# A change to a kernel

A Trainium2 kernel in raw Bass. Each change is traced through the code before it is run; then its result is given, and at the end why.

## The inputs

From the reference program:

~~~python
D_MODEL = 1024
BATCH = 1
SEQ = 512
DEPTH = 2
RW_HEADS = 8
RW_HEAD_DIM = 64
RW_WIDTH = RW_HEADS * RW_HEAD_DIM
RW_DECAY_RANK = 64
RW_ICLR_RANK = 64
RW_GATE_RANK = 128
RW_COLS = 3 * RW_WIDTH + RW_DECAY_RANK + RW_ICLR_RANK + RW_GATE_RANK
RW_GN_EPS = 64e-5
RET_HEADS = 4
RET_QK_DIM = 64
RET_V_DIM = 128
RET_QK_WIDTH = RET_HEADS * RET_QK_DIM
RET_V_WIDTH = RET_HEADS * RET_V_DIM
RET_COLS = 2 * RET_QK_WIDTH + 2 * RET_V_WIDTH
RET_CHUNK = 128
ROPE_BASE = 10000.0
SG_GROUPS = 4
SG_CHUNK = 128
SG_WIDTH = 512
SG_GROUP_DIM = SG_WIDTH // SG_GROUPS
SG_COLS = 2 * SG_WIDTH
N_BRANCH = 3
BRANCH_WIDTH = 512
GATE_COLS = N_BRANCH * D_MODEL
IN_COLS = RW_COLS + RET_COLS + SG_COLS + GATE_COLS
D_FF = 2816
CONV_WIDTH = 3
EPS = 1e-6
DEPTH_2 = 1
MEM_LEN = 256
HEAD_DIM = 64
CONV_CH = D_MODEL // 4
ATTN_HEADS = (3 * D_MODEL // 4) // HEAD_DIM
ATTN_WIDTH = ATTN_HEADS * HEAD_DIM
MIX_WIDTH = CONV_CH + ATTN_WIDTH
IN_WIDTH = 2 * CONV_CH + 3 * ATTN_WIDTH
MEM_HEADS = 4
def setup_inputs(seed=0):
    out = dict(first_inputs(seed))
    for name, value in second_inputs(seed + 1).items():
        if name != "x":
            out[name + "_2"] = value
    return out
def setup_inputs(seed=0):
    import zlib
    import numpy as np
    out = dict(_drawn_inputs(seed))
    spreads = {}
    factors = {'rw_w_up': 8.0,
     'rw_a0': 2.961,
     'rw_k_k': 3.79,
     'rw_k_a': 2.928,
     'rw_lnx_g': 2.936,
     'sg_ln_g': 3.261,
     'sg_ln_b': 5.347,
     'conv_ln_g_2': 3.464,
     'conv_ln_b_2': 4.935,
     'conv_out_g_2': 4.209,
     'xattn_norm_g_2': 8.0,
     'mem_norm_g_2': 8.0,
     'b_group_2': 26.408,
     'b_router_2': 58.08,
     'final_norm_g_2': 7.918,
     'moe_norm_g_2': 8.0}
    for name, (base, spread) in spreads.items():
        noise = np.random.default_rng([zlib.crc32(name.encode()), seed]).standard_normal(out[name].shape)
        drawn = base * np.exp(spread * noise) if base else spread * noise
        out[name] = __import__('jax').numpy.asarray(drawn.astype(out[name].dtype))
    for name, factor in factors.items():
        out[name] = (out[name] * factor).astype(out[name].dtype)
    return out
~~~

## The kernel

This version passes the check below. Parts that the changes do not touch are left out, as marked.

~~~python
from contextlib import ExitStack
import numpy as np
import concourse.bass as bass
from concourse import mybir
F32 = mybir.dt.float32
F32R = mybir.dt.float32r
ALU = mybir.AluOpType
ACT = mybir.ActivationFunctionType
AX = mybir.AxisListType
P = 128
D = 1024
S = 512
KD = D // P
DEPTH = 2
RW_W = 512
RW_T = 14
PAIRS = RW_W // P
# ... lines 18 to 54 left out
class Chain:
    def __init__(self, eng, sem):
        self.eng, self.sem, self.n = eng, sem, 0
    def __call__(self, ins):
        self.n += 1
        ins.then_inc(self.sem, 1)
        self.eng.wait_ge(self.sem, self.n)
    def restart(self):
        self.eng.sem_clear(self.sem)
# ... lines 64 to 68 left out
def next_fetch(T, sync, which, s):
    sync.dma_start(T.w[:, s, 0:KD * 256], pick(T.dram["next_w"], which, s)).then_inc(T.sems["next"]["w_full"][s], 16)
# ... lines 71 to 75 left out
def sem_set(nc, ctx, prefix, names):
    named, every = {}, []
    for n in names.split():
# ... lines 79 to 82 left out
    return {"all": every, **named}
def rsqrt(act, sem, before, out, sums, scale, eps):
    act.activation(out, sums, ACT.Ln, bias=eps, scale=scale).then_inc(sem, 1)
# ... lines 86 to 92 stand in the diff
              "kk_squared kk_summed guarded kk_rooted rk_ready rk_summed rk_taken "
              "r_rooted h_scaled tables_scaled early_hi early_lo copied_hi copied_lo")
Z_JOBS, EARLY_JOBS = 4, 12
class FrontWork:
    def __init__(self, nc, T, homes):
        def at(home, skip, name, *shape, dt=F32):
            return over(nc, home + skip * 1024, "front_" + name, *shape, dt=dt)
        y_sg, y_rw, p, alpha, runs, beta, bonus, spare = homes
# ... lines 101 to 110 left out
        self.v, self.rows, self.wsT = at(beta, 0, "v", 4, S), at(bonus, 0, "rows", 2, S), at(bonus, 6, "wsT", S)
        self.mix_bias = at(spare, 12, "mix_bias", S)
        self.causal, self.sg_tmp = at(spare, 26, "causal", S), over(nc, T.w_home + KD * 256 * 4, "front_sg_tmp", 2, S)
        self.w, self.a = at(spare, 0, "w", PAIRS, S), at(y_rw, 0, "a", PAIRS, S)
        self.tmp, self.norm = at(spare, 8, "tmp", 2, S), at(spare, 22, "norm", 2, S)
        self.up, self.chunk_start = at(spare, 14, "up", RW_W), at(spare, 16, "chunk_start", S)
# ... lines 117 to 123 stand in the diff
    return n if n < RW_FIRST else (4, 0, 5, 1, 6, 2, 7, 3, 8, 9, 10, 11)[n - RW_FIRST]
def front_phase(nc, T, f, stale, weights, layer, R, homes, y_ret, y_sg):
    p, nxt = R.p, T.sems["next"]
    jobs, half = 2 * FRONT_CHUNKS, KD // 2
    col = lambda name, j: T.lc[:, LCOLS[name][0] + j:LCOLS[name][0] + j + 1]
    B = FrontWork(nc, T, homes)
# ... lines 130 to 134 left out
    with ExitStack() as ctx:
        def part(name, *shape, dt=F32):
            return ctx.enter_context(nc.sbuf_tensor(f"front_{name}", [P, *shape], dt))
        w_hi, w_lo = part("w_hi", 2, KD, P, dt=F32R), part("w_lo", 2, KD, P, dt=F32R)
# ... lines 139 to 141 left out
        def raw(c, t):
            s = c % 2
            if token_chunk(c):
                return T.w[:, s, t * half * 256:(t + 1) * half * 256].rearrange("p (k c) -> p k c", k=half)
            return T.w[:, s, 0:KD * 256].rearrange("p (k c) -> p k c", k=KD)[:, :, t * P:t * P + P]
        def split(w, c, t):
# ... lines 148 to 153 stand in the diff
        def _(sync):
            clear(sync, stale)
            sync.dma_start(B.cossin[:, :, :], T.dram["ret_cossin"]).then_inc(f["ret_loaded"], 16)
# ... lines 157 to 159 left out
                f["sg_loaded"], 16)
            sync.dma_start(B.causal[:, :], T.dram["causal"]).then_inc(f["sg_loaded"], 16)
            sync.dma_start(B.rows[:, :, :].rearrange("p a b -> p (a b)"),
# ... lines 163 to 169 stand in the diff
                    sync.dma_start(B.up[:, :], R.up()[:, 0, :]).then_inc(f["prep_loaded"], 16)
                    sync.dma_start(B.chunk_start[:, :], T.dram["chunk_start"]).then_inc(f["prep_loaded"], 16)
                    sync.dma_start(B.mix_bias[:, :], T.dram["sg_rows"][ds(layer, 1), 2 * S:3 * S].to_broadcast(
                        [P, S])).then_inc(f["prep_loaded"], 16)
        @block.gpsimd
        def _(pool):
            def low(n):
                c, t = n // 2, n % 2
                pool.wait_ge(f["w_hi"], n + 1)
                nc.gpsimd.tensor_tensor(split(w_lo, c, t), raw(c, t), split(w_hi, c, t).bitcast(F32),
                                        ALU.subtract).then_inc(f["w_lo"], 1)
            def scale_tokens(m):
                pool.wait_ge(f["centred"], m + 1)
                nc.gpsimd.tensor_tensor(v[:, m, :], v[:, m, :], B.rows[:, 0, :], ALU.mult).then_inc(f["scaled"], 1)
                pool.wait_ge(f["scaled"], m + 1)
                nc.gpsimd.tensor_tensor(v[:, m, :], v[:, m, :], B.rows[:, 1, :], ALU.add).then_inc(f["normed"], 1)
            def grow(j):
                pool.wait_ge(f["run_ready"], 2 * j + 2)
                pool.wait_ge(f["rk_ready"], j + 1)
                nc.gpsimd.tensor_tensor(p[:, 4 + j, :], p[:, 4 + j, :], B.w[:, j, :], ALU.mult)
# ... lines 190 to 201 stand in the diff
                c, t = n // 2, n % 2
                pe.wait_ge(f["w_hi"], n + 1)
                hi, lo = split(w_hi, c, t), split(w_lo, c, t)
# ... lines 205 to 208 left out
                for m in range(4):
                    bank = T.ps[m // 2][:, (m % 2) * 256:(m % 2) * 256 + 256]
                    if t == 0 and m % 2 == 0:
# ... lines 212 to 218 stand in the diff
                                                  stop=t == 1 and m % 2 == 1 and k == half - 1 and w is lo)
                    if t == 1 and m == 1:
                        mm.then_inc(f["half"], 1)
                mm.then_inc(f["done"], 1)
            def feature_job(n):
                c, t = n // 2, n % 2
                pe.wait_ge(f["took"][t], c)
# ... lines 226 to 228 left out
                    pe.wait_ge(f["copied_hi"], KD)
                    pe.wait_ge(f["copied_lo"], KD)
                for k in range(KD):
# ... lines 232 to 238 stand in the diff
            def rotate(t):
                if t == 0:
                    pe.wait_ge(f["ret_loaded"], 48)
                pe.wait_ge(f["took"][t % 2], t // 2 + 1)
# ... lines 243 to 252 left out
            def values(h):
                if h == 0:
                    for t in range(2):
                        pe.wait_ge(f["took"][t], 4)
# ... lines 257 to 264 left out
            def squares(h):
                pe.wait_ge(f["mean_ready"], 1)
# ... lines 267 to 290 left out
            def sum_kk(j):
                if j:
                    pe.wait_ge(f["guarded"], j)
                else:
                    pe.wait_ge(f["decay_ready"], PAIRS)
                    pe.wait_ge(f["rate_ready"], PAIRS)
# ... lines 297 to 305 left out
            for n in range(jobs):
# ... lines 307 to 329 left out
        def _(act):
            def high(n):
                c, t = n // 2, n % 2
                if c < 2:
                    act.wait_ge(nxt["w_full"][c], 16)
                else:
                    act.wait_ge(f["w_full"][c % 2], 16 * (c // 2))
                nc.scalar.copy(split(w_hi, c, t), raw(c, t)).then_inc(f["w_hi"], 1)
# ... lines 338 to 356 left out
            def take(n):
# ... lines 358 to 362 left out
                if n >= U_FIRST:
                    return nc.scalar.activation(u[:, n - U_FIRST, :], bank, ACT.Gelu)
# ... lines 365 to 385 left out
            def grow(j):
                act.wait_ge(f["scanned"], j + 1)
                nc.scalar.activation(R.runs[:, j, :, 1:C + 1], by_chunk(B.w[:, j, :]), ACT.Exp,
                                     scale=-DECAY).then_inc(f["run_ready"], 1)
                nc.scalar.activation(B.w[:, j, :], B.w[:, j, :], ACT.Exp, scale=DECAY).then_inc(f["run_ready"], 1)
# ... lines 391 to 401 left out
            def take_rk(j):
# ... lines 403 to 405 left out
                nc.scalar.copy(R.bonus[:, j, :], T.ps[7][:, :]).then_inc(f["rk_taken"], 1)
# ... lines 407 to 409 left out
            for n in range(jobs):
# ... lines 411 to 413 left out
                if token_chunk(c) and t == 1:
                    act.wait_ge(f["half"], TOKEN_CHUNKS.index(c) + 1)
                    take_tokens(n, 0).then_inc(f["took"][0], 1)
                act.wait_ge(f["done"], n + 1)
                if n + 2 < jobs:
                    high(n + 2)
                if token_chunk(c):
                    if t == 1:
                        take_tokens(n, 1).then_inc(f["took"][1], 1)
                else:
                    take(n).then_inc(f["took"][t], 1)
# ... lines 425 to 438 left out
                if n in (22, 23):
                    grow(2 * (n - 22))
                    grow(2 * (n - 22) + 1)
# ... lines 442 to 446 left out
        def _(dve):
            link = Chain(dve, f["clock"])
# ... lines 449 to 462 left out
            def head_out(h):
                dve.wait_ge(f["rooted"], 2 * h + 2)
                link(nc.vector.tensor_tensor(B.ret_tmp[:, 0, :], T.ps[6][:, :], B.rstd[:, :], ALU.mult))
                dve.wait_ge(f["took"][h % 2], 5 + h // 2)
                nc.vector.tensor_tensor(y_ret[:, h, :], B.ret_tmp[:, 0, :], g[:, h, :], ALU.mult).then_inc(
                    f["ret_done"], 1)
            def shift(t, n, d):
                dve.wait_ge(f["took"][n % 2], n // 2 + 1)
                nc.vector.tensor_tensor(d[:, 1:S], p[:, t, 0:S - 1], p[:, t, 1:S], ALU.subtract)
                link(nc.vector.tensor_scalar(d[:, 0:1], p[:, t, 0:1], -1.0, None, ALU.mult))
                nc.vector.scalar_tensor_tensor(out=p[:, t, :], in0=d, scalar=col("mu", t), in1=p[:, t, :],
                                               op0=ALU.mult, op1=ALU.add).then_inc(f["shifted"], 1)
                shifts.append(t)
                dve.wait_ge(f["shifted"], len(shifts))
            def measure(m):
                if m % 2 == 0:
                    dve.wait_ge(f["took"][m // 2], TOKEN_CHUNKS[3] + 1)
                link(nc.vector.bn_stats(stats[:, m, :], v[:, m, :]))
                nc.vector.bn_aggr(mv[:, m, :], stats[:, m, :]).then_inc(f["stats"], 1)
            def centre(m):
                dve.wait_ge(f["sg_rooted"], 2)
                nc.vector.tensor_scalar(v[:, m, :], v[:, m, :], mv[:, m, 0:1], sg_rstd[:, m:m + 1], ALU.subtract,
                                        ALU.mult).then_inc(f["centred"], 1)
            def mix_tmp(group):
                return (B.sg_tmp, B.tmp)[group // 2][:, group % 2, :]
# ... lines 488 to 492 left out
            def gate_group(group):
                n = U_FIRST + group
                dve.wait_ge(f["took"][n % 2], n // 2 + 1)
                nc.vector.tensor_tensor(y_sg[:, group, :], mix_tmp(group), u[:, group, :], ALU.mult)
            def scan(j):
# ... lines 498 to 505 stand in the diff
                if j >= 2:
                    dve.wait_ge(f["kk_summed"], j - 1)
                nc.vector.tensor_tensor(B.sq[:, j % 2, :], kk, kk, ALU.mult).then_inc(f["kk_squared"], 1)
                dve.wait_ge(f["rate_ready"], j + 1)
                d = B.tmp[:, 0, :]
# ... lines 511 to 521 left out
            def betas(j):
                kk, d = R.alpha[:, j, :], B.tmp[:, 0, :]
                dve.wait_ge(f["kk_rooted"], 2 * j + 2)
                link(nc.vector.tensor_tensor(kk, kk, B.norm[:, j % 2, :], ALU.mult))
                link(nc.vector.tensor_tensor(d, kk, B.a[:, j, :], ALU.mult))
                dve.wait_ge(f["run_ready"], 2 * j + 2)
# ... lines 528 to 533 stand in the diff
            def scale_h():
                dve.wait_ge(f["r_rooted"], 2)
                for k in range(KD):
# ... lines 537 to 545 left out
            def low_h():
                for k in range(KD):
                    dve.wait_ge(f["early_hi"], k + 1)
                    nc.vector.tensor_tensor(B.early_lo(k), B.scaled(k), B.early_hi[:, k, :].bitcast(F32),
                                            ALU.subtract).then_inc(f["early_lo"], 1)
# ... lines 551 to 567 left out
            for h in range(RET_HEADS):
                decays(h)
                if h == 3:
                    shift(12, 12, B.sg_tmp[:, 0, :])
                    shift(13, 13, B.sg_tmp[:, 1, :])
# ... lines 573 to 575 left out
            dve.wait_ge(f["prep_loaded"], 48)
            for m in range(4):
                measure(m)
# ... lines 579 to 604 stand in the diff
                gate_group(group)
def rwkv_chunk_phases(nc, T, pre, rec, R):
    U = 2 * PAIRS
    heads = (slice(0, C), slice(C, 2 * C))
    with ExitStack() as ctx:
        def sb(name, *shape):
            return ctx.enter_context(nc.sbuf_tensor(f"rec_{name}", [P, *shape], F32))
        def own_buffers(X, units):
            X.LT, X.X, X.XT, X.T1, X.BT0, X.BT1 = (units(n) for n in "LT X XT T1 BT0 BT1".split())
            X.AkT, X.bT, X.kT, X.vT, X.AbrT, X.AkrT = (units(n) for n in "AkT bT kT vT AbrT AkrT".split())
# ... lines 615 to 622 left out
        M, Rs, Un = sb("M", PAIRS, C), sb("Rs", PAIRS, C), sb("Un", PAIRS, C)
# ... lines 624 to 640 left out
        for c in range(NCH // 4):
            with nc.Block() as block:
# ... lines 643 to 668 left out
                def _(dve):
                    for s, B in enumerate(sets):
# ... lines 671 to 676 left out
                        nc.vector.tensor_tensor(B.XT[:, :, :], ident, B.XT[:, :, :], ALU.subtract)
                        dve.wait_ge(pre[s]["products"], 2)
                        link(nc.vector.tensor_tensor(B.X[:, :, :], units(4 * s), mask(LEVELS + 3), ALU.mult))
                        nc.vector.tensor_tensor(B.X[:, :, :], ident, B.X[:, :, :], ALU.subtract).then_inc(
# ... lines 681 to 688 left out
                    for lev in range(LEVELS):
                        for s, B in enumerate(sets):
                            dve.wait_ge(pre[s]["xt_done"], lev + 1)
                            dve.wait_ge(pre[s]["x_ready"], lev + 1)
                            if lev < LEVELS - 1:
                                nc.vector.tensor_tensor(B.X[:, :, :], B.X[:, :, :], units(4 * s), ALU.subtract)
                            nc.vector.tensor_tensor(B.XT[:, :, :], B.XT[:, :, :], units(4 * s + 1),
                                                    ALU.subtract).then_inc(pre[s]["x_ready"], 1)
                @block.tensor
                def _(pe):
                    for s, B in enumerate(sets):
                        def of_tokens(t):
                            return [[t[q, n % PAIRS, chunk_tokens(4 * c + 2 * s + n // PAIRS)] for q in heads]
# ... lines 702 to 746 left out
            steps = [(n, sets[n // 2], PAIRS * (n % 2), 4 * (n % 2)) for n in range(4)]
            with nc.Block() as block:
# ... lines 749 to 753 left out
                def _(pe):
                    for n, B, first, bank in steps:
                        right, u, change, y = T.ps[bank:bank + 4]
                        now = chunk_tokens(4 * c + n)
                        def add(out, lhs, rhs, start, stop):
                            for j in range(PAIRS):
                                for h, q in enumerate(heads):
                                    mm = nc.tensor.matmul(out[q, j * C:j * C + C], lhs(q, j), rhs(q, j),
                                                          start=start and j == 0, stop=stop and j == PAIRS - 1)
# ... lines 763 to 781 left out
                def _(act):
                    for n, B, first, bank in steps:
                        right, u, change, y = T.ps[bank:bank + 4]
                        act.wait_ge(rec["right_done"], n + 1)
                        nc.scalar.copy(flat(Rs[:, :, :]), right[:, 0:PAIRS * C]).then_inc(rec["right_taken"], 1)
                        act.wait_ge(rec["u_done"], n + 1)
                        nc.scalar.mul(flat(Un[:, :, :]), u[:, 0:PAIRS * C], -1.0).then_inc(rec["u_taken"], 1)
                        act.wait_ge(rec["y_done"], n + 1)
                        nc.scalar.copy(R.y[:, :, chunk_tokens(4 * c + n)], y[:, 0:PAIRS * C].rearrange(
                            "p (j t) -> p j t", j=PAIRS)).then_inc(rec["y_taken"], 1)
                @block.vector
                def _(dve):
                    for n, B, first, bank in steps:
# ... lines 795 to 797 left out
                        nc.vector.tensor_tensor(flat(M[:, :, :]), flat(M[:, :, :]), T.ps[bank + 2][:, 0:PAIRS * C],
                                                ALU.add).then_inc(rec["dve"], 1)
                        dve.wait_ge(rec["dve"], n + 1)
                        nc.vector.tensor_tensor(M[:, :, :], M[:, :, :],
                                                R.runs[:, :, 4 * c + n, C:C + 1].to_broadcast([P, PAIRS, C]),
# ... lines 803 to 805 left out
BACK_SEMS = ("w_full*2 w_hi w_lo done clock loaded mean_done centred squared var_done rooted gate_done out_done "
# ... lines 807 to 821 left out
def back_fetch(T, sems, layer):
    def fetch(sync, c):
        s, full = c % 2, sems["w_full"][c % 2]
# ... lines 825 to 838 left out
class BackWork:
    def __init__(self, nc, home):
# ... lines 841 to 844 left out
        self.sq, self.up, self.rstd = at(68.125, "sq", PAIRS, S), at(84.125, "up", RW_W), at(124, "rstd", PAIRS, S)
        self.w_hi, self.w_lo = at(88, "w_hi", 2, KD, P, dt=F32R), at(96, "w_lo", 2, KD, P, dt=F32R)
# ... lines 847 to 850 left out
def back_phase(nc, T, f, stale, layer, R, y_ret, y_sg, home, gain):
    B = BackWork(nc, home)
# ... lines 853 to 860 left out
    def raw(n):
        c = back_chunk(n)
        s = c % 2
        if n < OUTS:
            tile, branch = n // 2, n % 2
            k, cols = slice(KD, 12) if branch else slice(0, KD), slice((tile % 2) * P, (tile % 2) * P + P)
            return T.w[:, s, 0:12 * 256].rearrange("p (k c) -> p k c", k=12)[:, k, cols]
        if n < UPS:
            t = (n - OUTS) % 2
            return T.w[:, s, t * KD * P:(t + 1) * KD * P].rearrange("p (k c) -> p k c", k=KD)
        if n < DOWNS:
            t = (n - UPS) % 2
            return T.w[:, s, 0:KD * 256].rearrange("p (k c) -> p k c", k=KD)[:, :, t * P:t * P + P]
        k, nk = DOWN_PARTS[(n - DOWNS) % 3]
        return T.w[:, s, 0:FT * P].rearrange("p (k c) -> p k c", k=FT)[:, k:k + nk, :]
# ... lines 876 to 879 left out
    def split(w, n):
        return w[:, n % 2, 0:depth(n), :]
    with nc.Block() as block:
        @block.sync
        def _(sync):
# ... lines 885 to 889 left out
            for c in range(2, BACK_CHUNKS):
                sync.wait_ge(f["w_lo"], BACK_LAST[c - 2] + 1)
                fetch(sync, c)
                if c == 13:
                    sync.wait_ge(f["out_done"], PAIRS)
# ... lines 895 to 900 left out
            for s in range(2):
                sync.wait_ge(f["w_lo"], BACK_LAST[BACK_CHUNKS - 2 + s] + 1)
                next_fetch(T, sync, layer + 1, s)
        @block.gpsimd
        def _(pool):
            def low(n):
                pool.wait_ge(f["w_hi"], n + 1)
                nc.gpsimd.tensor_tensor(split(B.w_lo, n), raw(n), split(B.w_hi, n).bitcast(F32),
                                        ALU.subtract).then_inc(f["w_lo"], 1)
            def low_h(half):
                for k in range(1, KD, 2):
                    pool.wait_ge(f["h_hi_act"], KD // 2 * half + k // 2 + 1)
                    nc.gpsimd.tensor_tensor(h_lo[:, k, halves[half]], B.h[:, k, :],
                                            h_hi[:, k, halves[half]].bitcast(F32), ALU.subtract).then_inc(
                                                f["h_lo_pool"], 1)
            for n in range(BACK_JOBS):
                low(n)
# ... lines 918 to 922 left out
        def _(pe):
            def passes(n, bank, hi, lo, cols, start, stop):
# ... lines 925 to 928 left out
                pe.wait_ge(f["w_lo"], n + 1)
                for k, (x_hi, x_lo) in enumerate(zip(hi, lo)):
                    mm = nc.tensor.matmul(bank, B.w_lo[:, n % 2, k, :], x_hi[:, cols], start=False,
# ... lines 932 to 941 left out
                passes(2 * i, T.ps[bank][:, :], *h_tiles, every, True, True).then_inc(f["done"], 1)
# ... lines 943 to 945 left out
                passes(2 * i + 1, T.ps[bank + 1][:, :], *tiles, every, True, True).then_inc(f["done"], 1)
            def means():
                for j in range(PAIRS):
                    nc.tensor.matmul(T.ps[4 + j][:, :], T.head_ones[:, :], y_rw[:, j, :], start=True,
                                     stop=True).then_inc(f["mean_done"], 1)
            def variances():
                for j in range(PAIRS):
# ... lines 953 to 955 left out
            def out_gates():
                pe.wait_ge(f["loaded"], 16)
                pe.wait_ge(f["rooted"], PAIRS)
                for j in range(PAIRS):
# ... lines 960 to 971 left out
            def out_tile(m):
                n = OUTS + m
                if m == 0:
                    pe.wait_ge(f["gate_done"], PAIRS)
                    pe.wait_ge(f["out_done"], PAIRS)
# ... lines 977 to 979 left out
                if m == 0:
# ... lines 981 to 984 left out
                    pe.wait_ge(f["w_lo"], n + 1)
                    for k in range(KD):
                        nc.tensor.matmul(T.ps[4][:, :], B.w_lo[:, n % 2, k, :], B.m_hi[:, k, :], start=False, stop=False)
# ... lines 988 to 993 left out
                    passes(n, T.ps[4 + m % 2][:, :], *m_tiles, every, True, True).then_inc(f["done"], 1)
# ... lines 995 to 1003 left out
            def up_first(t, half):
# ... lines 1005 to 1011 left out
                pe.wait_ge(f["w_lo"], n + 1)
                for k in range(KD):
                    nc.tensor.matmul(bank, B.w_lo[:, t, k, :], h_hi[:, k, cols], start=False, stop=False)
# ... lines 1015 to 1027 left out
                passes(n, T.ps[2 * (j % 2) + t][:, :], *h_tiles, every, True, True).then_inc(f["done"], 1)
# ... lines 1029 to 1080 left out
        def _(act):
            def high(n):
                if n < BACK_JOBS:
                    c = back_chunk(n)
                    act.wait_ge(f["w_full"][c % 2], back_loaded(c))
                    nc.scalar.copy(split(B.w_hi, n), raw(n)).then_inc(f["w_hi"], 1)
# ... lines 1087 to 1089 left out
            def squares():
                for j in range(PAIRS):
                    act.wait_ge(f["centred"], j + 1)
                    nc.scalar.activation(B.sq[:, j, :], y_rw[:, j, :], ACT.Square).then_inc(f["squared"], 1)
            def roots():
                for j in range(PAIRS):
# ... lines 1096 to 1098 left out
                for j in range(PAIRS):
# ... lines 1100 to 1127 left out
            for i in range(24):
# ... lines 1129 to 1141 left out
                if i == 9:
                    act.wait_ge(f["out_done"], PAIRS)
# ... lines 1144 to 1189 left out
        def _(dve):
            link = Chain(dve, f["clock"])
            def low_y(tiles, before):
                for n, k in enumerate(range(tiles.start, tiles.stop)):
                    dve.wait_ge(f["y_hi"], before + n + 1)
                    nc.vector.tensor_tensor(B.y_lo[:, k, :], y[k], B.y_hi[:, k, :].bitcast(F32),
                                            ALU.subtract).then_inc(f["y_lo"], 1)
            def centre():
                for j in range(PAIRS):
# ... lines 1199 to 1202 left out
            def finish_out(j):
                yj = y_rw[:, j, :]
                dve.wait_ge(f["rooted"], PAIRS + j + 1)
                link(nc.vector.scalar_tensor_tensor(out=yj, in0=yj, scalar=col("lnx_g", j), in1=B.rstd[:, j, :],
                                                    op0=ALU.mult, op1=ALU.mult))
                link(nc.vector.scalar_tensor_tensor(out=yj, in0=yj, scalar=col("lnx_b", j), in1=R.bonus[:, j, :],
# ... lines 1209 to 1224 left out
            def low_m(m):
                dve.wait_ge(f["m_hi"], m + 1)
                nc.vector.tensor_tensor(B.m_lo[:, m, :], B.merged[:, m, :], B.m_hi[:, m, :].bitcast(F32),
                                        ALU.subtract).then_inc(f["m_lo"], 1)
# ... lines 1229 to 1244 left out
            def norm_half_low(half):
                cols = halves[half]
                for k in range(0, KD, 2):
                    dve.wait_ge(f["h_hi_dve"], KD // 2 * half + k // 2 + 1)
                    nc.vector.tensor_tensor(h_lo[:, k, cols], B.h[:, k, :], h_hi[:, k, cols].bitcast(F32),
                                            ALU.subtract).then_inc(f["h_lo_dve"], 1)
            def convolve(j):
# ... lines 1252 to 1268 left out
                nc.vector.tensor_tensor(lo, product, hi.bitcast(F32), ALU.subtract).then_inc(f["made"], 1)
# ... lines 1270 to 1305 left out
            for m in range(KD):
# ... lines 1307 to 1309 left out
                nc.vector.scalar_tensor_tensor(out=h_lo[:, m, :], in0=xT[:, m, :], scalar=T.ng[:, m:m + 1],
                                               in1=h_hi[:, m, :].bitcast(F32), op0=ALU.mult, op1=ALU.subtract)
# ... lines 1312 to 1342 left out
def shared_sems(nc, ctx):
    return {name: sem_set(nc, ctx, name, names) for name, names in (
        ("stored", "done scaled"), ("next", "w_full*2 cols gains"))}
START_SEMS = "x_full*8 loaded ones_ready gains_made z_hi squared_act squared_pool"
def start_phase(nc, T, sems):
    with nc.sbuf_tensor([P, KD, S], F32) as sq, nc.Block() as block:
# ... lines 1349 to 1384 left out
        def _(dve):
# ... lines 1386 to 1389 left out
            for k in range(KD):
                dve.wait_ge(sems["z_hi"], k + 1)
                nc.vector.scalar_tensor_tensor(out=T.h_lo[:, k, :], in0=T.xT[:, k, :], scalar=T.ng[:, k:k + 1],
                                               in1=T.h_hi[:, k, :].bitcast(F32), op0=ALU.mult, op1=ALU.subtract)
# ... lines 1394 to 1396 left out
def layers(nc, ctx, T):
    ss = lambda prefix, names: sem_set(nc, ctx, prefix, names)
    back, start = ss("back", BACK_SEMS), ss("start", START_SEMS)
    front, pre, rec = (ss("front", FRONT_SEMS), (ss("pre0", RWKV_PRE_SEMS), ss("pre1", RWKV_PRE_SEMS)),
# ... lines 1401 to 1405 left out
    with nc.Fori(0, DEPTH) as layer:
        gain = lambda name: T.lc[:, LCOLS[name][0]:LCOLS[name][1]]
        w_in = lambda c: pick(d["w_in"], layer, c)
        with ExitStack() as rw:
# ... lines 1410 to 1417 left out
            R.alpha, R.runs, R.beta, R.bonus = (keep("rw_alpha", PAIRS, S), keep("rw_runs", PAIRS, NCH, C + 1),
                                                keep("rw_beta", PAIRS, S), keep("rw_bonus", PAIRS, S))
# ... lines 1420 to 1438 left out
MID_SEMS = ("w_full*2 w_hi w_lo done took*2 tables_loaded band_loaded conv_loaded mem_loaded clock "
# ... lines 1440 to 1450 left out
class MidWork:
    def __init__(self, nc, T, home):
        def at(skip, name, *shape, dt=F32):
            return over(nc, home + int(skip * 1024), "mid_" + name, *shape, dt=dt)
        self.w_hi, self.w_lo = at(0, "w_hi", 2, KD, P, dt=F32R), at(8, "w_lo", 2, KD, P, dt=F32R)
# ... lines 1456 to 1473 left out
class Routing:
    def __init__(self, nc, T, home):
# ... lines 1476 to 1490 left out
        self.before, self.slots = then("before", P), then("slots", SLOTS)
# ... lines 1492 to 1500 left out
        self.em, self.tie, self.oh1, self.oh2 = (then(n, 4, E) for n in "em tie hot1 hot2".split())
        self.m0, self.m1, self.m2, self.t1, self.t2, self.g1, self.g2 = (
            then(n, 4, 1) for n in "m0 m1 m2 t1 t2 g1 g2".split())
# ... lines 1504 to 1514 left out
def mid_phase(nc, T, f, stale, home, M, moe):
    B = MidWork(nc, T, home)
# ... lines 1517 to 1519 left out
    xT, half = T.xT, KD // 2
# ... lines 1521 to 1526 left out
    def raw(n):
        c, t = n // 2, n % 2
        if c in MID_TOKENS:
            return T.w[:, c % 2, t * half * 256:(t + 1) * half * 256].rearrange("p (k c) -> p k c", k=half)
        return T.w[:, c % 2, 0:KD * 256].rearrange("p (k c) -> p k c", k=KD)[:, :, t * P:t * P + P]
    def split(w, n):
        if n // 2 in MID_TOKENS:
            return w[:, n % 2, :, :].rearrange("p k c -> p (k c)").rearrange("p (k c) -> p k c", k=half)
        return w[:, n % 2, :, :]
# ... lines 1536 to 1548 left out
    with nc.Block() as block:
        @block.sync
        def _(sync):
            clear(sync, stale)
            def fetch(c):
                sync.dma_start(T.w[:, c % 2, 0:KD * 256], pick(T.dram["w_mid"], c)).then_inc(f["w_full"][c % 2], 16)
# ... lines 1555 to 1560 left out
            for c in range(2, MID_CHUNKS):
                sync.wait_ge(f["w_lo"], 2 * (c - 2) + 2)
# ... lines 1563 to 1576 left out
        def _(pool):
            def low(n):
                pool.wait_ge(f["w_hi"], n + 1)
                nc.gpsimd.tensor_tensor(split(B.w_lo, n), raw(n), split(B.w_hi, n).bitcast(F32),
                                        ALU.subtract).then_inc(f["w_lo"], 1)
# ... lines 1582 to 1609 left out
        def _(pe):
            def columns(n, bank, hi, lo, ks, start, stop):
# ... lines 1612 to 1616 left out
                pe.wait_ge(f["w_lo"], n + 1)
# ... lines 1618 to 1620 left out
            def feature_job(n, hi, lo, width=S, hook=None, late_hook=None):
                c, t = n // 2, n % 2
                bank = T.ps[t][:, 0:width]
                pe.wait_ge(f["took"][t], c)
# ... lines 1625 to 1641 left out
                pe.wait_ge(f["w_lo"], n + 1)
# ... lines 1643 to 1645 left out
            def tokens_job(n, tiles, hi_of, lo_of):
# ... lines 1647 to 1649 left out
                for m in range(tiles):
                    b, o = (m // 2, m % 2) if tiles == 4 else (m, 0)
                    bank = T.ps[b][:, o * 256:o * 256 + 256]
                    if t == 0 and o == 0:
                        pe.wait_ge(f["took"][b], c)
                    for lhs, w in ((hi_of, hi), (lo_of, hi), (hi_of, lo)):
                        if w is lo and m == 0:
                            pe.wait_ge(f["w_lo"], n + 1)
# ... lines 1658 to 1663 left out
            def out_job(n):
                t = n % 2
                hi, lo = (lambda k: T.h_hi[:, k, :]), (lambda k: T.h_lo[:, k, :])
                pe.wait_ge(f["took"][t], n // 2)
# ... lines 1668 to 1701 left out
            def turn(n):
# ... lines 1703 to 1705 left out
                pe.wait_ge(f["took"][n % 2], n // 2 + 1)
# ... lines 1707 to 1734 left out
            def values(g):
# ... lines 1736 to 1742 left out
                for b in range(2):
                    pe.wait_ge(f["took"][b], V_JOBS[g // 2] // 2 + 1)
# ... lines 1745 to 1779 left out
            def cross_scores(h):
                first = 2 + 2 * (h % 2)
                pe.wait_ge(f["took"][1], CROSS // 2 + h + 1)
                pe.wait_ge(f["took"][0], CROSS // 2 + h + 1)
# ... lines 1784 to 1875 left out
            def out_part(n, ks):
                c, t = n // 2, n % 2
                if ks[0] == 0:
                    pe.wait_ge(f["took"][t], c)
# ... lines 1880 to 1925 left out
            def turn_root():
                pe.wait_ge(f["r_rooted"], 2)
                pe.wait_ge(f["took"][0], MID_CHUNKS)
# ... lines 1929 to 1932 left out
            def rank():
                pe.wait_ge(f["chosen_ready"], 1)
                pe.wait_ge(f["took"][1], MID_CHUNKS)
# ... lines 1936 to 1961 left out
        def _(act):
            def high(n):
                if n < MID_JOBS:
                    c = n // 2
                    if c < 2:
                        act.wait_ge(T.sems["next"]["w_full"][c], 16)
                    else:
                        act.wait_ge(f["w_full"][c % 2], 16 * (c // 2))
                    nc.scalar.copy(split(B.w_hi, n), raw(n)).then_inc(f["w_hi"], 1)
            def root(sem, before, out, sums, scale, eps):
                rsqrt(nc.scalar, f[sem], before, out, sums, scale, T.eps(eps))
            def take(n):
                c, t = n // 2, n % 2
                bank = T.ps[t]
                if n < 4:
                    nc.scalar.copy(B.ag[:, n, :], bank[:, :]).then_inc(f["took"][t], 1)
                elif n in TURNED:
                    nc.scalar.copy(pair(n), bank[:, :]).then_inc(f["took"][t], 1)
                elif n in V_JOBS:
# ... lines 1981 to 1983 left out
                    for m in range(4):
# ... lines 1985 to 1987 left out
                        if m % 2:
                            ins.then_inc(f["took"][m // 2], 1)
                elif MEM_V <= n < OUT_2 and t == 1:
                    x = (n - MEM_V) // 2
                    for m in range(2):
                        nc.scalar.activation(B.mem_v[:, m, 256 * x:256 * x + 256], T.ps[m][:, 0:256], ACT.Identity,
                                             scale=B.rm_col[:, m:m + 1]).then_inc(f["took"][m], 1)
                elif CROSS <= n < CROSS_OUT:
                    nc.scalar.copy(B.q[:, n - CROSS, :], bank[:, :]).then_inc(f["took"][t], 1)
# ... lines 1997 to 2051 left out
            def weigh_tile(k):
                act.wait_ge(f["took"][k % 2], (CROSS_OUT + k) // 2 + 1)
# ... lines 2054 to 2170 left out
        def _(dve):
# ... lines 2172 to 2209 left out
            def low_mem():
                for k in range(KD):
                    dve.wait_ge(f["mem_hi"], k + 1)
                    nc.vector.scalar_tensor_tensor(out=mem_lo(k), in0=B.mem[:, k, :], scalar=gain("mem_norm_g_2", k),
                                                   in1=B.mem_hi[:, k, :].bitcast(F32), op0=ALU.mult,
                                                   op1=ALU.subtract).then_inc(f["mem_lo"], 1)
# ... lines 2216 to 2252 left out
            def put(g):
                dve.wait_ge(f["a_hi"], g + 1)
                dve.wait_ge(f["a_squared"], g + 1)
                nc.vector.scalar_tensor_tensor(out=T.h_lo[:, 2 + g, :], in0=T.ps[6][:, :],
                                               scalar=gain("attn_out_g_2", g), in1=T.h_hi[:, 2 + g, :].bitcast(F32),
                                               op0=ALU.mult, op1=ALU.subtract).then_inc(f["a_lo"], 1)
            def early_a():
                for g in range(3):
                    dve.wait_ge(f["a_hi"], g + 1)
                    nc.vector.scalar_tensor_tensor(out=T.h_lo[:, 2 + g, :], in0=B.a[:, g, :],
                                                   scalar=gain("attn_out_g_2", g),
                                                   in1=T.h_hi[:, 2 + g, :].bitcast(F32), op0=ALU.mult,
                                                   op1=ALU.subtract).then_inc(f["a_lo"], 1)
            def scale_gates():
                dve.wait_ge(f["took"][0], 2)
                dve.wait_ge(f["took"][1], 2)
# ... lines 2269 to 2304 left out
            def norm_conv():
# ... lines 2306 to 2310 left out
                for t in range(2):
                    dve.wait_ge(f["conv_hi"], t + 1)
                    nc.vector.tensor_tensor(T.h_lo[:, t, :], acc[:, t, :], T.h_hi[:, t, :].bitcast(F32),
                                            ALU.subtract).then_inc(f["conv_lo"], 1)
            def take_mem_k(n):
                dve.wait_ge(f["mem_rooted"], 2)
                dve.wait_ge(f["done"], n + 1)
                nc.vector.tensor_tensor(B.mem_k[:, n - MEM_K, :], T.ps[n % 2][:, 0:MEM_LEN], B.rm,
                                        ALU.mult).then_inc(f["took"][n % 2], 1)
            def add_mixed(n):
# ... lines 2321 to 2326 left out
                dve.sem_inc(f["took"][t], 1)
                nc.vector.tensor_tensor(xT[:, k, :], xT[:, k, :], B.rot_tmp[:, :], ALU.add).then_inc(f["x_added"], 1)
                dve.wait_ge(f["zx_hi"], k + 1)
                nc.vector.scalar_tensor_tensor(out=B.zx_lo[:, k, :], in0=xT[:, k, :],
                                               scalar=gain("xattn_norm_g_2", k),
                                               in1=B.zx_hi[:, k, :].bitcast(F32), op0=ALU.mult,
                                               op1=ALU.subtract).then_inc(f["zx_lo"], 1)
# ... lines 2334 to 2352 left out
            def cross_low(h):
                for e in range(2):
                    dve.wait_ge(f["o_hi"], 2 * h + e + 1)
                    nc.vector.tensor_tensor(T.h_lo[:, 2 * h + e, :], T.ps[2 + 2 * (h % 2) + e][:, :],
                                            T.h_hi[:, 2 * h + e, :].bitcast(F32), ALU.subtract).then_inc(f["o_lo"], 1)
            def low_tile(k):
                dve.wait_ge(f["tile_hi"], k + 1)
                nc.vector.tensor_tensor(M.tile(M.h_lo, k), T.ps[2 + k % 3][:, :].rearrange("p (m c) -> p m c", m=4),
                                        M.tile(M.h_hi, k).bitcast(F32), ALU.subtract).then_inc(f["tile_lo"], 1)
            def weigh_last_tile():
                dve.wait_ge(f["took"][last % 2], MID_CHUNKS)
# ... lines 2364 to 2413 left out
            for n in range(MID_JOBS):
# ... lines 2415 to 2424 left out
                if n >= CROSS_OUT:
                    dve.wait_ge(f["done"], n + 1)
                    nc.vector.tensor_tensor(xT[:, n - CROSS_OUT, :], xT[:, n - CROSS_OUT, :], T.ps[n % 2][:, :],
                                            ALU.add).then_inc(f["took"][n % 2], 1)
# ... lines 2429 to 2487 left out
def experts_phase(nc, T, sems, stale, M, quads, first_quad, first=False):
# ... lines 2489 to 2493 left out
    with nc.Block() as block:
# ... lines 2495 to 2500 left out
        def in_loop(eng, n, first=0):
# ... lines 2502 to 2721 left out
        def _(dve):
# ... lines 2723 to 2738 left out
            def make_gates():
                step, v, E = Chain(dve, sems["clock"]), nc.vector, N_EXPERTS
                v.tensor_tensor(M.ge[:, :, :], M.lg[:, :, 0:N_GROUPS],
                                M.m0[:, :, :].to_broadcast([P, 4, N_GROUPS]), ALU.subtract).then_inc(sems["maxed"], 1)
                v.tensor_tensor(M.t1[:, :, :], M.m2[:, :, :], M.m1[:, :, :], ALU.subtract).then_inc(sems["maxed"], 1)
# ... lines 2744 to 2769 left out
            for q, s, more in quads_and_more(dve):
                for b in range(2):
# ... lines 2772 to 2776 left out
                    for half in range(2):
# ... lines 2778 to 2782 left out
                        nc.vector.scalar_tensor_tensor(out=y_lo[:, o], in0=y_banks[half][:, :],
                                                       scalar=slot_gate[:, s, 2 * b:2 * b + 1], in1=y_hi[:, o].bitcast(F32),
                                                       op0=ALU.mult, op1=ALU.subtract).then_inc(sems["y_lo"], 1)
# ... lines 2786 to 2816 left out
                sync.dma_start(out[:, k, :], T.hT[:, k, :]).then_inc(sems["done"], 16)
            clear(sync, stale)
            sync.wait_ge(sems["done"], 16 * KD)
# ... lines 2820 to 2894 left out
def layout(a):
# ... lines 2896 to 2906 left out
    low = np.concatenate([a["rw_w_up"], a["rw_a_up"]], axis=1)
# ... lines 2908 to 2967 left out
~~~

## The check

Each version is built for the chip and then run in the instruction-level simulator with its race detector on. The run must end, and the outputs must be finite and agree with the reference within bounds. A version can fail by a data race, a semaphore race, a deadlock, NaN or inf, wrong values, a read of memory that it has not written, or a refusal by the build. The simulator fills memory that was never written with NaN and refuses most reads of bytes that still belong to an earlier tile. The race detector takes semaphore waits and drains, with what follows from them, as order. Queue order serves between TensorE's matmuls and transposes, except in the row-tile case below; on another engine it does not order a compute instruction's write after an earlier compute instruction's read, whatever the distance. It also counts as data races, when nothing orders them, two engines on one PSUM bank and 32-partition quadrant, reads included; two matmuls from different row tiles of one tiling mode into one bank and quadrant; and two Pool instructions in which different Q7 cores both read or both write the same 16 partitions, the cores being counted from each operand's start partition. A wait on an engine's compute instruction covers its earlier compute instructions. Most reads of SBUF or PSUM bytes last written under another tensor's name are refused, padding included.

## Change 1, to the kernel above

~~~diff
--- before.py
+++ after.py
@@ -86,7 +86,7 @@
     act.wait_ge(sem, before + 1)
     act.activation(out, out, ACT.Exp, scale=-0.5).then_inc(sem, 1)
 FRONT_CHUNKS = 17
-FRONT_SEMS = ("w_full*2 w_hi w_lo done half took*2 clock mean_ready "
+FRONT_SEMS = ("w_full*2 w_hi w_lo w_lo_dve done half took*2 clock mean_ready "
               "ret_loaded rotated rot_summed scored decayed summed squared sq_summed rooted ret_done "
               "sg_loaded w_masked stats sg_shifted sg_rooted normed mixed centred scaled "
               "prep_loaded shifted low_ready decay_summed rate_summed decay_ready rate_ready scanned run_ready grown "
@@ -117,7 +117,7 @@
         self.sq, self.rk = at(spare, 18, "sq", 2, S), over(nc, T.w_home + (12 + KD) * 256 * 4, "front_rk", 2, S)
 FRONT_ORDER = (0, 1, 2, 3, 4, 5, 6, 9, 10, 11, 12, 13, 14, 15, 16, 7, 8)
 TOKEN_CHUNKS = (2, 3, 7, 8)
-RW_FIRST, U_FIRST = 18, 30
+RW_FIRST, U_FIRST, DVE_LOW = 18, 30, 20
 def token_chunk(c):
     return c in TOKEN_CHUNKS
 def front_tile(n):
@@ -148,6 +148,11 @@
             if token_chunk(c):
                 return w[:, t, :, :].rearrange("p k c -> p (k c)").rearrange("p (k c) -> p k c", k=half)
             return w[:, t, :, :]
+        def wait_low(eng, n):
+            if n < DVE_LOW:
+                eng.wait_ge(f["w_lo"], n + 1)
+            else:
+                eng.wait_ge(f["w_lo_dve"], n - DVE_LOW + 1)
         def by_chunk(ap):
             return ap.rearrange("p (c t) -> p c t", c=NCH)
         @block.sync
@@ -163,7 +168,7 @@
                            T.dram["sg_rows"][ds(layer, 1), 0:2 * S].to_broadcast([P, 2 * S])).then_inc(
                                f["sg_loaded"], 16)
             for c in range(2, FRONT_CHUNKS):
-                sync.wait_ge(f["w_lo"], 2 * (c - 2) + 2)
+                wait_low(sync, 2 * (c - 2) + 1)
                 sync.dma_start(T.w[:, c % 2, 0:KD * 256], weights(FRONT_ORDER[c])).then_inc(f["w_full"][c % 2], 16)
                 if c == 10:
                     sync.wait_ge(f["ret_done"], RET_HEADS)
@@ -190,12 +195,12 @@
                 nc.gpsimd.tensor_tensor(by_chunk(p[:, j, :]), by_chunk(p[:, j, :]), R.runs[:, j, :, 1:C + 1],
                                         ALU.mult).then_inc(f["grown"], 1)
             nc.gpsimd.memset(mean128[:, :], 1.0 / P).then_inc(f["mean_ready"], 1)
-            for n in range(jobs):
+            for n in range(DVE_LOW):
                 low(n)
-                if n in (21, 22, 23, 24):
-                    scale_tokens(n - 21)
-                if n in (26, 28, 30, 32):
-                    grow((n - 26) // 2)
+            for m in range(4):
+                scale_tokens(m)
+            for j in range(PAIRS):
+                grow(j)
         @block.tensor
         def _(pe):
             def tokens_job(n):
@@ -212,7 +217,7 @@
                         pe.wait_ge(f["took"][m // 2], c)
                     for lhs, w in ((h_hi, hi), (h_lo, hi), (h_hi, lo)):
                         if w is lo and m == 0:
-                            pe.wait_ge(f["w_lo"], n + 1)
+                            wait_low(pe, n)
                         for k in range(half):
                             mm = nc.tensor.matmul(bank, lhs(half * t + k)[:, m * P:m * P + P], w[:, k, :],
                                                   start=t == 0 and m % 2 == 0 and k == 0 and lhs is h_hi and w is hi,
@@ -232,7 +237,7 @@
                     nc.tensor.matmul(T.ps[t][:, :], w_hi[:, t, k, :], h_hi(k), start=(k == 0), stop=False)
                 for k in range(KD):
                     nc.tensor.matmul(T.ps[t][:, :], w_hi[:, t, k, :], h_lo(k), start=False, stop=False)
-                pe.wait_ge(f["w_lo"], n + 1)
+                wait_low(pe, n)
                 for k in range(KD):
                     mm = nc.tensor.matmul(T.ps[t][:, :], w_lo[:, t, k, :], h_hi(k), start=False, stop=(k == KD - 1))
                 mm.then_inc(f["done"], 1)
@@ -498,8 +503,16 @@
                 dve.wait_ge(f["decay_ready"], j + 1)
                 nc.vector.tensor_tensor_scan(B.w[:, j, :], B.chunk_start[:, :], B.w[:, j, :], 0.0, ALU.mult,
                                              ALU.add).then_inc(f["scanned"], 1)
+            def low(n):
+                dve.wait_ge(f["w_hi"], n + 1)
+                nc.vector.tensor_tensor(split(w_lo, n // 2, n % 2), raw(n // 2, n % 2),
+                                        split(w_hi, n // 2, n % 2).bitcast(F32), ALU.subtract).then_inc(
+                                            f["w_lo_dve"], 1)
+            def shift_key(j):
+                low(RW_FIRST + 2 * j + 2)
+                shift(4 + j, RW_FIRST + 2 * j, B.tmp[:, 0, :])
             def keys(j):
-                shift(4 + j, RW_FIRST + 2 * j, B.tmp[:, 0, :])
+                low(RW_FIRST + 2 * j + 3)
                 shift(j, RW_FIRST + 1 + 2 * j, B.tmp[:, 1, :])
                 r, k, kk = p[:, j, :], p[:, 4 + j, :], R.alpha[:, j, :]
                 link(nc.vector.tensor_scalar(kk, k, col("k_k", j), None, ALU.mult))
@@ -528,6 +541,7 @@
                 nc.vector.tensor_tensor(R.beta[:, j, :], d, B.w[:, j, :], ALU.mult)
                 link(nc.vector.tensor_tensor(by_chunk(kk), by_chunk(kk), R.runs[:, j, :, 0:C], ALU.mult))
             def bonus(j):
+                low(RW_FIRST + 10 + j)
                 shift(8 + j, RW_FIRST + 8 + j, B.tmp[:, 1, :])
                 dve.wait_ge(f["rk_taken"], j + 1)
                 link(nc.vector.tensor_tensor(R.bonus[:, j, :], R.bonus[:, j, :], p[:, 8 + j, :], ALU.mult))
@@ -579,26 +593,32 @@
             for m in range(4):
                 centre(m)
             scan(0)
+            shift_key(0)
             keys(0)
             scan(1)
+            shift_key(1)
             scan(2)
             keys(1)
             scan(3)
+            shift_key(2)
             guard(0)
             keys(2)
             dve.wait_ge(f["mixed"], SG_GROUPS)
+            shift_key(3)
             betas(0)
             guard(1)
             keys(3)
+            bonus(0)
             betas(1)
             guard(2)
-            bonus(0)
+            bonus(1)
             betas(2)
             guard(3)
-            bonus(1)
             bonus(2)
+            low(32)
+            bonus(3)
+            low(33)
             betas(3)
-            bonus(3)
             for group in range(SG_GROUPS):
                 bias_group(group)
             for group in range(SG_GROUPS):
~~~

### Trace

1. Hunks in order.
- `FRONT_SEMS` gains `w_lo_dve`.
- `DVE_LOW = 20` is added beside `RW_FIRST = 18`, `U_FIRST = 30`.
- `wait_low(eng, n)` picks `w_lo >= n + 1` below 20, otherwise `w_lo_dve >= n - 19`.
- The sync refill of `T.w` slot `c % 2` uses `wait_low(sync, 2 * (c - 2) + 1)`.
- The Pool queue runs `low` for n = 0..19 only, then all `scale_tokens`, then all `grow`.
- The two tensor waits before the `w_lo` matmuls use `wait_low`.
- The vector queue gains `low`, `shift_key`, and a `low` inside `keys` and `bonus`; the call list is reordered, with bare `low(32)` and `low(33)`.

2. Semaphore name. `sem_set` makes one semaphore for this name, and `"all"` is printed in its return. The line that clears them for the next layer is left out in part. The total of semaphores cannot be formed; one is added.

3. Refill. For c = 2 the wait is `w_lo >= 2`, as before. For c = 11 it is n = 19, `w_lo >= 20`, which Pool reaches with `low(19)`. For c = 12 it is n = 21, `w_lo_dve >= 2`. For c = 16 it is n = 29, `w_lo_dve >= 10`. Each needs that the count implies the named job, so the issue order of the vector `low` calls matters. That is checked in step 6.

4. Operands of the new `low`. `w_lo` and `w_hi` are `[P, 2, KD, P]` in SBUF and `raw` is in `T.w`, all from partition 0, so the Trainium skill's VectorE warning about two SBUF inputs in different quadrants does not apply. The result dtype F32R on the vector engine also appears in `low_h` with `B.early_lo`. Does `low(20)` overwrite slot 0 while the tensor engine reads it? It waits `w_hi >= 21`; `high(20)` is issued after `act.wait_ge(f["done"], n + 1)` with n = 18, so job 18 has finished. The same line covers Pool's earlier write of that slot.

5. Progress at the switch. Job 20 needs `low(20)`, which stands after `scan(0)` in the vector queue. `scan(0)` needs `decay_ready`; where the tensor loop makes the decay sums is left out. `scale_tokens` now starts after `low(19)`, with its `centred` waits no longer ahead of any `low` that the tensor engine needs. ScalarE calls `grow(0)` and `grow(1)` at n = 22, needing `scanned >= 2`; `scan(1)` precedes `low(22)`. At n = 23 it needs `scanned >= 4`; `scan(3)` comes after `low(23)` and waits only on `decay_ready` in the printed lines. No cycle is visible. The tensor positions of `sum_kk` and of the mixing are left out, so their interplay with `betas(0)` ahead of `low(27)` cannot be fully closed.

6. Is the vector `low` sequence numeric? By hand:
- `shift_key(0)`: 18 + 2 = 20; `keys(0)`: 21. Counts 1, 2.
- `shift_key(1)`: 22; `keys(1)`: 23. Counts 3, 4.
- `shift_key(2)`: 24; `keys(2)`: 25. Counts 5, 6.
- `shift_key(3)`: 26; `keys(3)`: 27. Counts 7, 8.
- `bonus(0)`: `low(RW_FIRST + 10 + j)` = 28, count 9.
- `bonus(1)`: 29, count 10.
- `bonus(2)`: 30, count 11.
- bare `low(32)`: count 12.
- `bonus(3)`: `low(31)`, count 13.
- bare `low(33)`: count 14.

Jobs 32 and 31 are exchanged. Every job from 20 to 33 is served once, but the twelfth increment belongs to job 32 and not to job 31.

7. Can `low(32)` run before job 31? It waits `w_hi >= 33`. `high(32)` is issued on ScalarE at n = 30, after `done >= 31`, that is after job 30. Job 30 needs `w_lo_dve >= 11`, which `low(30)` gives. Chunk 16 is fetched after count 10. So `low(32)` starts without needing job 31 and raises `w_lo_dve` to 12.

8. What does job 31 do then? `feature_job(31)` has t = 1 and calls `wait_low(pe, 31)`, which is `w_lo_dve >= 12`. The increment of `low(32)` satisfies it. Its matmuls then read `w_lo[:, 1, k, :]`. The write of that slot for job 31 is `low(31)`, which is later in the vector queue and raises the count to 13. No wait joins them: `low(31)` waits only `w_hi >= 32`, and the tensor wait has already passed. This is a read and a write of the same SBUF bytes on two engines with no order. The slot otherwise holds the residual of job 29, so the product would also be wrong if the read came first.

9. Does another wait hold job 31 back? Its earlier wait, `pe.wait_ge(f["took"][t], c)` with c = 15, needs job 29 taken, which ScalarE does on its own. The tensor hooks near that place are left out, but the first `w_lo` matmul of job 31 would have to follow a vector event after `low(31)`. The printed events there include the `shifted` increment of `bonus(3)`, `low(33)` and the final `betas(3)`; nothing printed shows the tensor engine waiting on them.

10. A second consequence. Once job 31 finishes, ScalarE passes `done >= 32` at n = 31 and issues `high(33)`, which writes `w_hi` slot 1. `low(31)` reads `w_hi` slot 1 and is ordered with neither. That is a second unordered pair. Job 32 waits for 13, met by `low(31)`, by which time `low(32)` is done; job 33 waits for 14, met by `low(33)`. Only job 31 is short.

11. Remaining places. `shift_key(j)` uses `B.tmp[:, 0, :]` and ends, through `shift`, with `dve.wait_ge(f["shifted"], len(shifts))`, so the scratch is consumed before `betas` writes it as `d`. `shift(4, 18)` waits `took[0] >= 10`, and `shift(0, 19)` waits `took[1] >= 10`, so each `p` tile is evacuated first. `bonus(3)` shifts tile 11 after job 29. Pool's `grow(j)` keeps both of its waits, `run_ready` and `rk_ready`.

12. Weighing. The exchange of `low(32)` and `low(31)` leaves job 31's read of `w_lo` slot 1 unordered against the vector write, whatever the schedule, since the ordering edge is absent. Wrong values in the first u tile group would follow in the numbers, but with the race detector on, the unordered access is expected to be reported first. A hang through unseen tensor hooks around `sum_kk` remains possible but is not shown by printed lines. The forecast is a data race on `w_lo`.

Verdict before the run: it fails with a data race (chance of passing: 4 in 100).

### Result

The version failed with a data race.

~~~text
RaceCondition: Single-core race (core 0)
READ(front_w_lo) without proper synchronization with prior op WRITE(front_w_lo) which is DVE instruction #181, but this READ is only synchronized with DVE instructions through #180.
Prior Instruction I-2370 : DVE TensorTensor wait:S[front_w_hi]>=32 out=[dt.float32r@front_w_lo_set+1024:[[2048, 128], [1, 1024]]] in=[dt.float32@w_set+3200:[[6144, 128], [256, 8], [1, 128]], dt.float32@front_w_hi_set+1024:[[2048, 128], [1, 1024]]] op=AluOpType.subtract  update:S[front_w_lo_dve]++1
Current Instruction I-1687 :  PE Matmult wait:S[front_w_lo_dve]>=12 out=[dt.float32@bank1_set:[[512, 128], [1, 512]]] in=[dt.float32r@h_hi_49_50_set:[[4096, 128], [1, 512]], dt.float32r@front_w_lo_set+1024:[[2048, 128], [1, 128]]] start_tensor_calc=False stop_tensor_calc=False tile_size=(128, 128) tile_position=(0, 0) 
~~~

## Trying a fix

Steps 6 to 8 and 10 found it. The unordered `front_w_lo+1024` write is `low(31)` (`front_w_hi>=32`), vector instruction #181; job 31's Matmult waits `front_w_lo_dve>=12`, covering only #180, because `low(32)` supplies count 12. A repair must restore numeric order while keeping `low(32)` ahead of `bonus(3)`'s `rk_taken` wait.

~~~diff
--- before.py
+++ after.py
@@ -542,5 +542,6 @@
                 link(nc.vector.tensor_tensor(by_chunk(kk), by_chunk(kk), R.runs[:, j, :, 0:C], ALU.mult))
             def bonus(j):
-                low(RW_FIRST + 10 + j)
+                if j < PAIRS - 1:
+                    low(RW_FIRST + 10 + j)
                 shift(8 + j, RW_FIRST + 8 + j, B.tmp[:, 1, :])
                 dve.wait_ge(f["rk_taken"], j + 1)
@@ -616,4 +617,5 @@
             guard(3)
             bonus(2)
+            low(31)
             low(32)
             bonus(3)
~~~

The vector calls become 20 to 33 in order, so count 12 means `low(31)`. Job 31 then reads its own residual, and `high(33)` follows that read through `done`. `low(31)` needs only an earlier `w_hi` count than `low(32)`, so it adds no cycle. A hang remains possible if a left-out hook puts the last rk sum behind job 33, since `low(33)` still follows `bonus(3)`; another hidden race is the smaller risk. Chance of passing: 85 in 100.

The patched version passed the check.

The run confirms that the order 20 to 33 ends without a race or a hang; the patched version was not run on a chip. The patch cures the fault and gives up no part of the change. "A repair must restore numeric order while keeping `low(32)` ahead" overstates: numeric order is needed only while `wait_low` waits for `n - DVE_LOW + 1`, since a wait of job 31 for count 13 would also cover `low(31)`, and no printed line demands the second half, and where the rk sums stand was guessed from left-out lines.

## Why change 1 failed

The rule comes from the code: a wait on a shared counter covers job n only if job n's increment is among those its count takes in, and with waits for `n + 1` or `n - DVE_LOW + 1` increments in job order ensure that. Before the change Pool's single loop, `for n in range(jobs)` with `low(n)` first in its body, gave that order.

A chip is exposed too: the Trainium skill's architecture page says engines synchronise only through semaphores and calls unsynced access to the same memory a real hazard. An early read would likely take job 29's residual from the slot (not run).

The trace in hindsight. Step 6 decided it, by listing the vector calls in issue order. Steps 7 and 8 then reached the pair in the message.

One slip is in step 12: "the first u tile group". Job 31 fills `u[:, n - U_FIRST, :]` with n - 30 = 1, the second tile.

Step 10's second pair, `high(33)` against `low(31)` on `w_hi` slot 1, is not in the message. The patched version lacks it, because job 31 there waits for `low(31)` before `done` reaches 32.

Steps 2, 5 and 9 rested partly on left-out lines. The message settles step 9, since no hidden wait ordered job 31. The patched version settles the other two: it builds with the added semaphore, and its reordered queues do not hang.

To carry over. When a per-job producer is moved or reordered and its consumers wait on a job-indexed count, write out the producer calls in issue order, including those hidden in helpers, and check for each wait that the increment of the job it needs is among those its count takes in.
